# A change to a kernel

A Trainium2 kernel in raw Bass. Each change is traced through the code before it is run; then its result is given, and at the end why.

## The inputs

From the reference program:

~~~python
D_MODEL = 1024
BATCH = 1
SEQ = 256
DEPTH = 2
CHUNK = 64
D_FF = 4096
LN_EPS = 1e-5
NORM_EPS = 1e-6
H_A = 4
DK_A = 128
DV_A = 128
CONV_K = 4
A_QK = H_A * DK_A
A_V = H_A * DV_A
H_B = 4
D_B = 128
B_PREV = 8
REL_CLIP = 128
B_W = H_B * D_B
H_C = 8
HKV_C = 2
G_C = H_C // HKV_C
D_C = 64
WINDOW = 128
C_PREV = WINDOW // CHUNK
C_Q = H_C * D_C
C_KV = HKV_C * D_C
N_BRANCH = 3
IN_SPLITS = (A_QK, A_QK, A_V, H_A, H_A, A_V, B_W, B_W, B_W, C_Q, C_KV, C_KV)
D_IN = sum(IN_SPLITS)
N_EVEN = (DEPTH + 1) // 2
N_ODD = DEPTH // 2
EPS = 1e-6
ROPE_THETA = 10000.0
D_FF_2 = -(-(8 * D_MODEL) // (3 * 256)) * 256
CONV_WIDTH = D_MODEL // 2
POOL_WIDTH = D_MODEL - CONV_WIDTH
POOL_WINDOWS = (2, 4, 8, 16)
POOL_GROUP = POOL_WIDTH // len(POOL_WINDOWS)
SHORT_CONV_K = 3
EVEN_IN = 3 * CONV_WIDTH + POOL_WIDTH
HEAD_DIM = 64
NSA_WIDTH = D_MODEL // 2
NSA_HEADS = NSA_WIDTH // HEAD_DIM
NSA_KV_GROUPS = 2
GROUP_SIZE = NSA_HEADS // NSA_KV_GROUPS
KV_WIDTH = NSA_KV_GROUPS * HEAD_DIM
def setup_inputs(seed=0):
    out = dict(first_inputs(seed))
    for name, value in second_inputs(seed + 1).items():
        if name != "x":
            out[name + "_2"] = value
    return out
def setup_inputs(seed=0):
    import zlib
    import numpy as np
    out = dict(_drawn_inputs(seed))
    spreads = {}
    factors = {'b_in': 8.0,
     'a_log': 3.249,
     'gdn_norm_g': 8.0,
     'rel_bias': 8.0,
     'sinks': 8.0,
     'b_gate': 8.0,
     'q_norm_2': 8.0,
     'k_norm_2': 8.0,
     'cmp_pos_2': 6.027,
     'conf_dw_b_2': 7.311,
     'conf_ln_g_2': 4.925,
     'conf_ln_b_2': 8.0}
    for name, (base, spread) in spreads.items():
        noise = np.random.default_rng([zlib.crc32(name.encode()), seed]).standard_normal(out[name].shape)
        drawn = base * np.exp(spread * noise) if base else spread * noise
        out[name] = jnp.asarray(drawn.astype(out[name].dtype))
    for name, factor in factors.items():
        out[name] = (out[name] * factor).astype(out[name].dtype)
    return out
~~~

## The kernel

This version passes the check below. Parts that the changes do not touch are left out, as marked.

~~~python
from contextlib import ExitStack
from itertools import product
import numpy as np
import concourse.bass as bass
from concourse import mybir
ALU = mybir.AluOpType
ACT = mybir.ActivationFunctionType
AX = mybir.AxisListType.X
F = mybir.dt.float32
R = mybir.dt.float32r
P = 128
T = 256
# ... lines 13 to 59 left out
    before = np.where((i >= 64) & (j < 64), -NEG, abs(P + i - j))
# ... lines 61 to 79 left out
HALVES = [slice(0, 64), slice(64, P)]
CROSSED = [(HALVES[0], HALVES[1]), (HALVES[1], HALVES[0])]
QUADRANTS = [(r, r) for r in HALVES] + CROSSED
def csl(g):
    return slice(g * 64, g * 64 + 64)
def tsl(t):
    return slice(t * P, t * P + P)
# ... lines 87 to 97 left out
    def up(self, *events, by=1):
        self.count += by
        for event in events:
            self.value[event] = self.count
        return self.handle, by
class Signals:
    COMPUTE = [
# ... lines 105 to 115 left out
        "odd_v", "odd_a", "odd_g",
# ... lines 117 to 142 left out
        self.slots, self.after = [slot], after
        self.h, self.l = self.hi_out, self.lo_out = [self.part(v) for v in slot]
    def place_mixed(self, slot, after, mixed):
        self.slots, self.after, self.mixed = self.slots + [slot], self.after + after, mixed
# ... lines 147 to 152 left out
class Tiles:
    def __init__(self, nc, a, ctx):
# ... lines 155 to 168 left out
        self.PS = ctx.enter_context(nc.psum_tensor("PS", [P, 8, 512], F))
# ... lines 170 to 175 left out
        def at(kb, name, shape, dt=F):
# ... lines 177 to 182 left out
            return tile[tuple(slice(None) for _ in shape)]
# ... lines 184 to 262 left out
    def odd_tiles(self, at):
# ... lines 264 to 280 left out
        self.VCB = at(29.5, "VCB", [P, 4, 2, 64])
# ... lines 282 to 348 left out
class Program:
# ... lines 350 to 352 left out
    def wait_ge(self, name, event):
        sig = self.s[name]
        value = sig.value[event] if self.counted else 0
        if self.passed.get(name, 0) < value:
            self.passed[name] = value
            self.e.wait_ge(sig.handle, value)
# ... lines 359 to 361 left out
    def nothing(self, *args):
        pass
    begin = prepare = load_x = load = mix = cut = vectors = turn = turn_split = load_gb = load_rg = store = stored = nothing
    rows_part = cols_part = kv_part = residual = residual_last = keep_stats = norm_stats = norm_apply = rms_stats = nothing
    seven_part = seven_mix = seven_split = seven_ends = nothing
    tile_part = half_sum = silu_sum = hidden_sum = hidden_split = silu_gate = hidden = rel_begin = value_b = key_query = query_c = kv_out = kv_swap = kv_swapped = nothing
    decays_begin = decays_exp = decays_log = decays = z_gate = z_inputs = conv_in = conv_first = conv_taps = conv_silu = nothing
    scores = scores_c = sinks = alibi = softmax_max = softmax_exp = softmax_end = att_scale = att_turn = att_turned = att_out = out_hi = out_lo = nothing
    gate_bias = gate = branch_out = branch_a_out = gate_a = nothing
    gate_sums = gate_summed = gd_diag = gd_factors = gd_rows = gd_decay = gd_turn = gd_keys = gd_values = gd_products = gd_lower = gd_attend = nothing
    gd_flip = gd_flipped = gd_base = level_mask = level_first = level_mid = level_second = level_add = nothing
    gd_apply = gd_applied = gd_state = gd_new = gd_out = gd_update = gd_sum = gd_norm = nothing
    even_begin = pooled = mixed = convolved = even_values = channels = even_part = nothing
    odd_begin = load_w1 = odd_kv = odd_win = rotate = rotate_norms = keys_out = windows = odd_gate = odd_up = clear_vcb = nothing
    conv_out = conv_shift = conv_weights = conv_taps4 = conv_sum = paired = odd_q = cmp_hidden = cmp_turn = cmp_out = features = keys_double = nothing
    cmp_norm = cmp_keys = cmp_scores = cmp_probs = cmp_probs_turn = odd_scores = odd_max = odd_scale = odd_turn = odd_out = nothing
    conf_turn = conf_norm = conf_back = nothing
class TensorProgram(Program):
# ... lines 380 to 403 left out
    def rows_part(self, u, k0, t, parts, x, first, last):
        k = self.k
        self.wait_ge("lo", u.n)
        for kk in range(u.nk):
# ... lines 408 to 410 left out
            for off, width, bks in parts:
                if st:
                    self.emptied(bks[t])
                cs = slice(off, off + width)
# ... lines 415 to 435 left out
    def seven_part(self, u, kt, hs, bks, qs, x, first, last):
# ... lines 437 to 444 left out
        left, right = slice(0, 256), slice(256, 512)
# ... lines 446 to 570 left out
    def gd_products(self, l, j0, j1, b):
# ... lines 572 to 575 left out
        for g in range(8):
            for c, r in enumerate(HALVES):
                cols = slice(P * (g // 4) + 64 * c, P * (g // 4) + 64 * c + 64)
# ... lines 579 to 684 left out
    def conv_taps4(self, j, p, b):
        k = self.k
        self.wait_ge("odd_g", ("dg", 2 * j + p // 4))
# ... lines 688 to 690 left out
        for q in range(4):
            r = slice(32 * q, 32 * q + 32)
# ... lines 693 to 697 left out
    def paired(self, n, b):
        k = self.k
        self.wait_ge(f"d_pair{2 * n}", "landed")
        self.wait_ge(f"d_pair{2 * n + 1}", "landed")
        self.emptied(b)
        for g in range(2):
            ins = self.e.transpose(k.PS[:, b.n, tsl(g)], k.PRS[:, n, g].rearrange("p b d -> p (b d)"), k.ident)
        ins.then_inc(*self.s["mm"].up(b.full))
# ... lines 706 to 723 left out
    def features(self, kind, t, b):
        k = self.k
        if kind == "k":
            self.wait_ge("odd_g", ("kd", t))
# ... lines 728 to 754 left out
    def cmp_scores(self, bks):
# ... lines 756 to 761 left out
        for n in range(8):
            for par, b in enumerate(bks):
                r = slice(64 * par, 64 * par + 64)
# ... lines 765 to 795 left out
    def odd_out(self, I, b):
# ... lines 797 to 801 left out
        self.wait_ge("odd_a", ("vcb", 3))
        parts = [(x, kt) for x in range(2) for kt in range(t + 1)] + [None]
        for part, n in ([(part, n) for part in parts for n in range(2)] if t else
                        [(part, n) for n in range(2) for part in parts]):
            h = I.hs[n]
            if part is None:
                self.wait_ge("odd_a", "ptc")
                v, p = k.VCB[:, h // 2, h // 4, :], k.PTC[:, 2 * t + h % 2, :]
# ... lines 810 to 827 left out
class ScalarProgram(Program):
# ... lines 829 to 837 left out
    def cut(self, u):
# ... lines 839 to 842 left out
        if u.seven:
            self.wait_ge("mix", (u.n, "t4"))
            self.e.activation(u.hi_out, raw, ACT.Copy).then_inc(*self.s["hi"].up((u.n, "w")))
            self.e.activation(u.h2, u.mixed.rearrange("p k n -> p (k n)"), ACT.Copy).then_inc(*self.s["hi"].up(u.n))
            return
        self.e.activation(u.hi_out, raw, ACT.Copy).then_inc(*self.s["hi"].up(u.n))
    def turn_split(self, b, hi, lo, event):
        n = hi.shape[1]
        self.wait_ge("mm", b.full)
        self.e.activation(hi, self.k.PS[:, b.n, 0:n * P].rearrange("p (k n) -> p k n", k=n),
                          ACT.Copy).then_inc(*self.s["turn_hi"].up(event))
# ... lines 854 to 877 left out
    def half_sum(self, f, seq, sl, n, part, j, b, free):
        self.wait_each(free)
        self.wait_ge("mm", b.full)
        self.e.activation(f[2 + part][:, n, j * T:j * T + T], self.k.PS[:, b.n, 0:T],
                          ACT.Copy).then_inc(*self.s["ffn_a"].up((seq, sl, n, part, j)))
# ... lines 883 to 885 left out
    def hidden_split(self, f, seq, sl, n, event):
        kt = 4 * sl + 2 * n
        self.wait_ge("ffn_v", (seq, sl, n))
        self.e.activation(f[0][:, kt:kt + 2, :], f[3][:, n, :].rearrange("p (k n) -> p k n", k=2),
                          ACT.Copy).then_inc(*self.s["turn_hi"].up(event))
    def seven_split(self, f, hs, seq, sl, n, event):
        self.wait_ge("ffn_v", (seq, sl, n, "s4"))
        w = hs[0].shape[1]
        self.e.activation(hs[0], f[2][:, n, 0:w * P].rearrange("p (k n) -> p k n", k=w), ACT.Copy).then_inc(*self.s["turn_hi"].up(event))
    def seven_ends(self, seq, half, qs, q, scale, x_ready):
        self.wait_ge("mm", qs[0].full)
        self.e.activation(q, self.k.PS[:, qs[0].n, 0:256], ACT.Copy).then_inc(*self.s["ffn_a"].up((seq, "q1", half)))
# ... lines 898 to 911 left out
    def att_turned(self, A, b):
        n = len(A.blocks) * P
        self.wait_ge("mm", b.full)
        self.e.activation(A.pt[:, 0:n], self.k.PS[:, b.n, 0:n], ACT.Copy).then_inc(*self.s["att_a"].up((A.id, "pt")))
    def out_hi(self, event, b, nt, t0, t, hi, lo, rows=slice(0, P)):
        src = self.k.PS[rows, b.n, 0:nt * P].rearrange("p (k n) -> p k n", k=nt)
        self.wait_ge("mm", b.full)
        self.e.activation(hi[rows, t0:t0 + nt, tsl(t)], src, ACT.Copy).then_inc(*self.s["turn_hi"].up(event))
# ... lines 920 to 939 left out
    def conv_first(self, l, j):
        k = self.k
        self.wait_ge("proj_a", (l, "q", j))
        self.e.activation(k.QX[:, j, :], k.QP[:, j, 3:259], ACT.Copy,
# ... lines 944 to 963 left out
    def gd_flipped(self, l, n, to, b):
        k = self.k
        self.wait_ge("mm", b.full)
        self.e.activation(k.WF[to], k.PS[:, b.n, :], ACT.Copy).then_inc(*self.s["gdn_a"].up((l, to)))
    def level_mid(self, l, n, b, bx):
        k = self.k
        self.wait_ge("mm", b.full)
        self.e.activation(k.WF["PW"][:, 0:256], k.PS[:, b.n, 0:256], ACT.Copy)
        for r, to in CROSSED:
            ins = self.e.activation(k.WF["PW"][r, 256:512], k.PS[to, bx.n, 256:512], ACT.Copy)
        ins.then_inc(*self.s["gdn_a"].up((l, "pw", n)))
    def gd_applied(self, l, ub, wb):
        k = self.k
        for t in range(2):
            self.wait_ge("mm", ub[t].full)
            self.e.activation(k.W["UU"][:, 4 * t:4 * t + 4, :], k.PS[:, ub[t].n, :].rearrange("p (h n) -> p h n", h=4),
                              ACT.Copy).then_inc(*self.s["gdn_a"].up((l, "uu", t)))
        for c in range(2):
            self.wait_ge("mm", wb[c].full)
            self.e.activation(k.W["WT"][:, c], k.PS[:, wb[c].n, :].rearrange("p (g n) -> p g n", g=8),
                              ACT.Copy).then_inc(*self.s["gdn_a"].up((l, "wt", c)))
# ... lines 985 to 1006 left out
    def mixed(self, g, b):
        k = self.k
        self.wait_ge("mm", b.full)
        self.e.activation(k.YTH[:, 4 + g, :], k.PS[:, b.n, 0:T], ACT.Copy,
                          scale=k.vec["pool_scale"][:, g:g + 1]).then_inc(*self.s["even_a"].up(("yh", 4 + g)))
    def even_values(self, t, b):
        k = self.k
        self.wait_ge("mm", b.full)
        self.e.activation(k.RV[:, t, :], k.PS[:, b.n, :], ACT.Copy).then_inc(*self.s["even_a"].up(("rv", t)))
    def channels(self, t, b):
        k = self.k
        self.wait_ge("mm", b.full)
        self.wait_ge("even_g", "vp_pad")
        self.e.activation(k.VP[:, :, 16 + t * P:16 + t * P + P], k.PS[:, b.n, :].rearrange("p (k n) -> p k n", k=4),
                          ACT.Copy).then_inc(*self.s["even_a"].up(("vp", t)))
    def even_part(self, part, j, b):
        k = self.k
        if part == 1:
            self.wait_ge("mm", b.full)
            self.e.activation(k.CG[:, j, :], k.PS[:, b.n, 0:T], ACT.Copy).then_inc(*self.s["even_a"].up(("cg", j)))
        if part == 0:
            self.wait_ge("even_v", ("y", j))
            self.e.activation(k.YTH[:, j, :], k.YC[:, j, :], ACT.Copy).then_inc(*self.s["even_a"].up(("yh", j)))
    def odd_kv(self, t, b):
        k = self.k
        pv = k.PS[:, b.n, :].rearrange("p (x g d) -> p x g d", x=4, d=64)
        self.wait_ge("mm", b.full)
        self.e.activation(k.RT[t][:, 12:14, :], pv[:, 0], ACT.Copy)
        self.e.activation(k.VV[:, 2, t, :], k.PS[:, b.n, 128:256], ACT.Copy)
        self.e.activation(k.RT[t][:, 8:10, :], pv[:, 2], ACT.Copy)
        self.e.activation(k.VV[:, 0, t, :], k.PS[:, b.n, 384:512], ACT.Copy).then_inc(*self.s["odd_a"].up(("kv", t)))
    def odd_win(self, t, b):
        k = self.k
        self.wait_ge("mm", b.full)
        self.e.activation(k.RT[t][:, 10:12, :], k.PS[:, b.n, 0:128].rearrange("p (g d) -> p g d", d=64), ACT.Copy)
        self.e.activation(k.VV[:, 1, t, :], k.PS[:, b.n, 128:256], ACT.Copy)
        self.e.activation(k.SX[:, 256 + 24 * t:280 + 24 * t], k.PS[:, b.n, 256:280],
                          ACT.Sigmoid).then_inc(*self.s["odd_a"].up(("win", t), ("vv", t)))
    def rotate_norms(self, kind, h0, h1):
        k = self.k
        ms = k.MS[:, 0:24].rearrange("p (t h) -> p t h", t=2)[:, :, h0:h1]
        for t in range(2):
            self.wait_ge("odd_a", ("win", t) if kind == "k" else ("rq", t))
            self.e.activation(k.RO[t][:, h0:h1, :], k.RT[t][:, h0:h1, :],
                              ACT.Square).then_inc(*self.s["odd_a"].up(("rsq", kind, t)))
        self.wait_ge("odd_v", ("rsum", kind, 1))
        self.wait_ge("const_v", "eps")
        self.e.activation(ms, ms, ACT.Sqrt, bias=k.eps[1e-6], scale=1.0 / 64).then_inc(*self.s["odd_a"].up(("rroot", kind)))
    def odd_gate(self, j, b):
        k = self.k
        self.wait_ge("mm", b.full)
        self.e.activation(k.SGC[:, j, :], k.PS[:, b.n, 0:T], ACT.Tanh, scale=0.5).then_inc(*self.s["odd_a"].up(("sg", j)))
    def conv_sum(self, j0, b):
        k = self.k
        self.wait_ge("mm", b.full)
        self.wait_ge("vec", 2)
        for j in (j0, j0 + 1):
            self.e.activation(k.ZA[:, j, :], k.PS[:, b.n, j % 2 * T:j % 2 * T + T], ACT.Identity, scale=0.5,
                              bias=k.vec["conf_b"][:, j:j + 1]).then_inc(*self.s["odd_a"].up(("za", j)))
    def odd_q(self, t, b):
        k = self.k
        self.wait_ge("mm", b.full)
        self.e.activation(k.RT[t][:, 0:8, :], k.PS[:, b.n, :].rearrange("p (h d) -> p h d", d=64),
                          ACT.Copy).then_inc(*self.s["odd_a"].up(("rq", t)))
    def cmp_hidden(self, b):
        k = self.k
        self.wait_ge("mm", b.full)
        self.e.activation(k.G1, k.PS[:, b.n, 0:256], ACT.Gelu_apprx_tanh).then_inc(*self.s["odd_a"].up("g1"))
    def cmp_turn(self, b):
        k = self.k
        self.wait_ge("mm", b.full)
        for m in range(2):
            self.e.activation(k.GH[:, m], k.PS[:, b.n, tsl(m)].rearrange("p (g i) -> p g i", g=4)
                              .unsqueeze(2).to_broadcast([P, 4, 4, 32]), ACT.Copy).then_inc(*self.s["odd_a"].up(("gh", m)))
    def features(self, kind, t, b):
        k = self.k
        dst = k.KTT if kind == "k" else k.QTT
        self.wait_ge("mm", b.full)
        self.e.activation(dst[:, :, tsl(t)], k.PS[:, b.n, :].rearrange("p (k n) -> p k n", k=4),
                          ACT.Copy).then_inc(*self.s["odd_a"].up(("qkt", kind, t)))
# ... lines 1087 to 1103 stand in the diff
        self.e.activation(k.KCT, k.PS[:, b.n, 0:256].rearrange("p (g n) -> p g n", g=2)[:, :, 0:32],
                          ACT.Copy).then_inc(*self.s["odd_a"].up("kct"))
    def cmp_scores(self, bks):
        k = self.k
        self.wait_ge("odd_v", "cdiff")
        self.e.activation(k.PCM, k.PCM, ACT.Exp, scale=0.125).then_inc(*self.s["odd_a"].up("cexp"))
    def cmp_probs_turn(self, b):
        k = self.k
        self.wait_ge("mm", b.full)
        self.e.activation(k.PTC, k.PS[:, b.n, :].rearrange("p (m n) -> p m n", m=4), ACT.Copy).then_inc(*self.s["odd_a"].up("ptc"))
    def odd_turn(self, I, i, blocks, b):
        k = self.k
        c0 = i * 512
        self.wait_ge("mm", b.full)
        self.e.activation(I.pt[:, c0:c0 + 512], k.PS[:, b.n, :], ACT.Copy).then_inc(*self.s["odd_a"].up((I.id, "pt", i)))
    def conf_norm(self, t):
        k = self.k
        o = 44 + 8 * t
        self.wait_ge("odd_v", ("aggr", t))
        self.wait_ge("const_v", "eps")
        self.e.activation(k.ST[:, o:o + 1], k.ST[:, o + 7:o + 8], ACT.Sqrt, bias=k.eps[1e-6],
                          scale=1.0).then_inc(*self.s["odd_a"].up(("croot", t)))
    def conf_back(self, t, b):
        k = self.k
        self.wait_ge("mm", b.full)
        for j in range(4):
            ins = self.e.activation(k.ZS[:, j, tsl(t)], k.PS[:, b.n, tsl(j)], ACT.Silu,
                                    bias=k.vec["conf_lb"][:, j:j + 1], scale=k.vec["conf_lg"][:, j:j + 1])
        ins.then_inc(*self.s["odd_a"].up(("zs", t)))
        self.wait_ge("odd_a", ("zs", t))
        self.e.activation(k.OTH[:, 4:8, tsl(t)], k.ZS[:, :, tsl(t)], ACT.Copy).then_inc(*self.s["turn_hi"].up(("conf", t)))
class VectorProgram(Program):
    def begin(self):
        k = self.k
        self.e.memset(k.ST[:, 60:61], 1e-5)
        self.e.memset(k.ST[:, 62:63], 4e-5)
        self.e.memset(k.ST[:, 61:62], 1e-6).then_inc(*self.s["const_v"].up("eps"))
    def mix(self, u, mixed, free):
        k = self.k
        raw = u.raw(k)
        b11, b12, b21, b22 = [raw[:, m, c] for m in range(2) for c in (slice(0, 256), slice(256, 512))]
        t2, t3, t4 = [mixed[:, m, :] for m in range(3)]
        self.wait_ge(u.landed, u.n)
        self.wait_each(free)
        up = self.s["mix"].up
        self.e.tensor_tensor(t3, b22, b12, ALU.subtract).then_inc(*up((u.n, "t3")))
        self.wait_ge("mix", (u.n, "t3"))
        self.e.tensor_tensor(b12, b12, b11, ALU.subtract).then_inc(*up((u.n, "t1")))
        self.wait_ge("mix", (u.n, "t1"))
        self.e.tensor_tensor(t2, b22, b12, ALU.subtract).then_inc(*up((u.n, "t2")))
        self.wait_ge("mix", (u.n, "t2"))
        self.e.tensor_tensor(t4, b21, t2, ALU.subtract).then_inc(*up((u.n, "t4")))
    def cut(self, u):
        raw = u.raw(self.k)
        if u.seven:
            self.wait_ge("hi", (u.n, "w"))
            self.e.tensor_tensor(u.lo_out, raw, u.hi_out.bitcast(F), ALU.subtract).then_inc(*self.s["lo"].up((u.n, "w")))
            self.wait_ge("hi", u.n)
            self.wait_ge("mix", (u.n, "t4"))
            self.e.tensor_tensor(u.l2, u.mixed.rearrange("p k n -> p (k n)"), u.h2.bitcast(F),
                                 ALU.subtract).then_inc(*self.s["lo"].up(u.n))
            return
        self.wait_ge("hi", u.n)
        self.e.tensor_tensor(u.lo_out, raw, u.hi_out.bitcast(F), ALU.subtract).then_inc(*self.s["lo"].up(u.n))
    def vectors(self, g, b):
        k = self.k
        r, c0 = k.staged[g]
        self.wait_ge("mm", b.full)
        self.e.tensor_copy(k.VEC[:, c0:c0 + r], k.PS[:, b.n, 0:r]).then_inc(*self.s["vec"].up(g))
    def turn_split(self, b, hi, lo, event):
        n = hi.shape[1]
        self.wait_ge("turn_hi", event)
        self.e.tensor_tensor(lo, self.k.PS[:, b.n, 0:n * P].rearrange("p (k n) -> p k n", k=n), hi.bitcast(F),
                             ALU.subtract).then_inc(*self.s["turn_lo"].up(event))
    def residual(self, seq, half, t, b, scale, x_ready):
        k = self.k
        xs = k.X[:, t, half * 512:half * 512 + 512]
        self.wait_ge("mm", b.full)
        self.wait_each(x_ready)
        self.e.scalar_tensor_tensor(out=xs, in0=xs, scalar=scale, in1=k.PS[:, b.n, :], op0=ALU.mult,
# ... lines 1184 to 1203 left out
    def norm_apply(self, seq, t, gb):
# ... lines 1205 to 1208 left out
        for half in range(2):
            hs = slice(half * 512, half * 512 + 512)
# ... lines 1211 to 1220 left out
    def rms_stats(self, seq, t, rg, x_half):
# ... lines 1222 to 1227 left out
        for half in range(2):
            hs = slice(half * 512, half * 512 + 512)
# ... lines 1230 to 1247 left out
        up = self.s["ffn_v"].up
# ... lines 1249 to 1264 left out
        up = self.s["ffn_v"].up
# ... lines 1266 to 1368 left out
    def out_lo(self, event, b, nt, t0, t, hi, lo, rows=slice(0, P)):
# ... lines 1370 to 1375 left out
        up = self.s["gdn_v"].up
# ... lines 1377 to 1389 left out
        up = self.s["gdn_v"].up
# ... lines 1391 to 1402 left out
        up = self.s["gdn_v"].up
# ... lines 1404 to 1443 left out
        up = self.s["gdn_v"].up
# ... lines 1445 to 1468 left out
    def gd_keys(self, l, t, b):
        k = self.k
        g4 = slice(4 * t, 4 * t + 4)
# ... lines 1472 to 1477 left out
    def gd_values(self, l, t, b):
        k = self.k
        g4 = slice(4 * t, 4 * t + 4)
# ... lines 1481 to 1543 left out
    def gd_sum(self, l, t, ba, bb):
# ... lines 1545 to 1547 left out
        r = slice(0, P) if t else HALVES[1]
# ... lines 1549 to 1555 left out
    def gd_norm(self, l, t):
        k = self.k
        up = self.s["gdn_v"].up
        g4 = slice(4 * t, 4 * t + 4)
# ... lines 1560 to 1586 left out
    def gate_a(self, l, half, t, b):
        k = self.k
        hs = slice(half * 512, half * 512 + 512)
# ... lines 1590 to 1593 left out
    def branch_a_out(self, l, half, t, b):
        k = self.k
        hs = slice(half * 512, half * 512 + 512)
# ... lines 1597 to 1660 left out
    def rotate_norms(self, kind, h0, h1):
        k = self.k
        up = self.s["odd_v"].up
# ... lines 1664 to 1673 left out
        self.wait_ge("odd_g", "nw")
# ... lines 1675 to 1678 left out
    def rotate(self, kind, t, h0, h1):
        k = self.k
        up = self.s["odd_v"].up
        cos = heads(k.CO[:, C_COS + 32 * t:C_COS + 32 * t + 32], h1 - h0)
        sin = heads(k.CO[:, C_SIN + 32 * t:C_SIN + 32 * t + 32], h1 - h0)
        x1, x2 = k.RT[t][:, h0:h1, 0:32], k.RT[t][:, h0:h1, 32:64]
        y1, y2 = k.RO[t][:, h0:h1, 0:32], k.RO[t][:, h0:h1, 32:64]
        if kind == "c":
            self.wait_ge("odd_a", ("kv", t))
        else:
            self.wait_ge("odd_v", ("rn", kind, t))
        self.wait_ge("d_const", "landed")
        self.e.tensor_tensor(y1, x1, cos, ALU.mult).then_inc(*up(("y1", kind, t)))
        self.e.tensor_tensor(y2, x2, cos, ALU.mult).then_inc(*up(("y2", kind, t)))
        if t:
            self.wait_ge("odd_v", ("ro", kind, 0))
        self.e.tensor_tensor(k.TM[0][:, h0:h1], x2, sin, ALU.mult).then_inc(*up(("ta", kind, t)))
        self.e.tensor_tensor(k.TM[1][:, h0:h1], x1, sin, ALU.mult).then_inc(*up(("tb", kind, t)))
        self.wait_ge("odd_v", ("ta", kind, t))
        self.e.tensor_tensor(y1, y1, k.TM[0][:, h0:h1], ALU.subtract).then_inc(*up(("y1s", kind, t)))
        self.wait_ge("odd_v", ("tb", kind, t))
        self.e.tensor_tensor(y2, y2, k.TM[1][:, h0:h1], ALU.add).then_inc(*up(("ro", kind, t)))
    def odd_up(self, j, b):
# ... lines 1702 to 1704 left out
        self.wait_ge("odd_g", "zc_pad")
        self.e.scalar_tensor_tensor(out=k.ZC[:, j, 30:30 + T], in0=k.SGC[:, j, :], scalar=1.0, in1=k.PS[:, b.n, 0:T],
                                    op0=ALU.add, op1=ALU.mult).then_inc(*self.s["odd_v"].up(("zc", j)))
    def paired(self, n, b):
        k = self.k
        base_ = k.PS[:, b.n, 0:256]
        src = bass.AP(base_.tensor, base_.offset, [list(base_.ap[0]), [1, 16], [P, 2], [8, 15]])
        po = k.vec["cmp_pos"][:, 16 * n:16 * n + 16].unsqueeze(2).unsqueeze(3).to_broadcast([P, 16, 2, 15])
        self.wait_ge("mm", b.full)
        self.wait_ge("odd_g", ("fb0", n))
        self.e.tensor_tensor(k.FB[n][:, :, :, 0:15], src, po, ALU.add).then_inc(*self.s["odd_v"].up(("fb", n)))
    def cmp_norm(self, b):
        k = self.k
        up = self.s["odd_v"].up
        kr = k.PS[:, b.n, 0:128].rearrange("p (g d) -> p g d", g=2)
        ms, kn = k.MS[:, 24:26], k.KCN[:, :, 0, :]
        self.wait_ge("odd_a", "ksq")
# ... lines 1722 to 1725 left out
        self.e.tensor_tensor(kn, kr, over(ms, 64), ALU.mult).then_inc(*up("kn0"))
        self.wait_ge("odd_v", "kn0")
# ... lines 1728 to 1733 left out
        up = self.s["odd_v"].up
# ... lines 1735 to 1748 left out
        up = self.s["odd_v"].up
# ... lines 1750 to 1783 left out
    def odd_scale(self, I):
        k = self.k
        h0 = I.hs[0]
        for A in I.views:
            self.wait_ge("att_a", (A.id, "exp"))
        self.e.reciprocal(I.rc, I.sum).then_inc(*self.s["odd_v"].up((I.id, "rec")))
        self.wait_ge("odd_v", (I.id, "rec"))
        rc = I.rc.rearrange("p (a b) -> p a b", b=2)
        if I.t:
            self.e.tensor_tensor(rc, rc, k.GA[:, 1, h0:h0 + 2, 1:3], ALU.mult).then_inc(*self.s["odd_v"].up((I.id, "rc")))
        else:
            for x in range(2):
                ins = self.e.tensor_tensor(rc[:, x, :], rc[:, x, :], k.GA[:, 0, h0:h0 + 3:2, 1 + x], ALU.mult)
            ins.then_inc(*self.s["odd_v"].up((I.id, "rc")))
        self.wait_ge("odd_v", (I.id, "rc"))
        for i, A in enumerate(I.views):
            self.e.tensor_tensor(A.pv, A.pv, over(A.rc, I.nk), ALU.mult).then_inc(*self.s["odd_v"].up((I.id, "p", i)))
# ... lines 1801 to 1805 left out
        up = self.s["odd_v"].up
# ... lines 1807 to 1820 left out
class GpsimdProgram(Program):
    def begin(self):
        k = self.k
        self.e.memset(k.STG[2][96:128, :], 0.0).then_inc(*self.s["odd_g"].up("last_tap"))
        for n, (g, dst, src) in enumerate(k.stage_loads):
            self.wait_ge("hi", 11 + n // 2)
            if g == 2:
                self.wait_ge("odd_g", "last_tap")
# ... lines 1829 to 1923 left out
    def odd_begin(self):
# ... lines 1925 to 1930 left out
        self.e.tensor_copy(k.NW[:, 10:12, :], heads(kn[:, 64:128], 2)).then_inc(*self.s["odd_g"].up("nw"))
    def odd_win(self, t, b):
        k = self.k
        if t == 0:
            self.wait_ge("odd_a", ("kv", 1))
            self.e.memset(k.ZC[:, :, 0:30], 0.0)
            self.e.memset(k.ZC[:, :, 30 + T:], 0.0).then_inc(*self.s["odd_g"].up("zc_pad"))
# ... lines 1938 to 1947 left out
    def windows(self):
# ... lines 1949 to 1956 left out
        for n in range(2):
            self.e.memset(k.FB[n], 0.0).then_inc(*self.s["odd_g"].up(("fb0", n)))
    def keys_double(self):
        k = self.k
        for t in range(2):
            self.wait_ge("odd_v", ("ro", "k", t))
            self.e.tensor_copy(k.KD2[:, t], k.RO[t][:, 8:12, :].unsqueeze(2).to_broadcast([P, 4, 2, 64])).then_inc(
                *self.s["odd_g"].up(("kd", t)))
    def clear_vcb(self):
        self.wait_ge("mm", "hidden")
        self.e.memset(self.k.VCB, 0.0).then_inc(*self.s["odd_g"].up("vcb0"))
    def conv_out(self, half):
        k = self.k
        self.wait_ge("odd_v", ("zc", 2 * half + 1))
        self.wait_ge("odd_g", "zc_pad")
# ... lines 1972 to 1982 left out
    def conv_weights(self, n):
# ... lines 1984 to 1993 left out
        ins.then_inc(*self.s["odd_g"].up(("dg", n)))
class SyncProgram(Program):
    def load_x(self, t, half):
        hs = slice(512 * half, 512 * half + 512)
# ... lines 1998 to 2014 left out
class Item:
# ... lines 2016 to 2023 left out
    def rows(self, h):
        return slice(64 * (h % 2), 64 * (h % 2) + 64)
# ... lines 2026 to 2037 left out
class Walk:
# ... lines 2039 to 2127 left out
    def drop(self, b, *events):
        self.banks.append((b.n, list(events)))
# ... lines 2130 to 2703 left out
                more = not (t and c)
                b = self.bank() if more else None
                bb = self.bank() if c else None
                e.gd_out(l, t, c, bb, b)
                if more:
                    e.gd_update(l, t, c, b)
                    self.drop(b, ("gdn_v", (l, "state", 2 * t + c)))
                    fill(2)
            e.gd_sum(l, t, ba, bb)
            self.drop(ba, ("gdn_v", (l, "of", t)))
            self.drop(bb, ("gdn_v", (l, "o", t)))
        e.gd_norm(l, 1)
        ot[0] = self.turn_hl(lambda i: k.WF["O0"][:, tsl(i)], 4, 0, *k.OH["a"], 0, [[("gdn_v", (l, "gated", 0))]])
        fill(4)
        ot[1] = self.turn_hl(lambda i: k.WF["O1"][:, tsl(i)], 4, 1, *k.OH["a"], 0, [[("gdn_v", (l, "gated", 1))]])
    def mixer_even(self):
        k, e = self.k, self.e
        w = self.a["w_in_even_2"][0]
        e.even_begin(self.x_done[0] + self.x_done[1])
        todo = []
        def channels(t):
            b = self.bank()
            e.channels(t, b)
            self.drop(b, ("even_a", ("vp", t)))
        def mixed(g):
            b = self.bank()
            e.mixed(g, b)
            self.drop(b, ("even_v", ("yl", 4 + g)))
        bks = [self.bank(), self.bank()]
        run(self.rows(w, 8, 1536, [(0, 512, bks)], self.x, first_n=4))
        for t in range(2):
            e.even_values(t, bks[t])
            self.drop(bks[t], ("even_a", ("rv", t)))
        todo += [lambda: channels(0), lambda: channels(1)]
        for j in range(4):
            todo.append(lambda j=j: e.pooled(j))
            if j:
                todo.append(lambda j=j: mixed(j - 1))
        todo.append(lambda: mixed(3))
        for part in (1, 2, 0):
            bks = [self.bank() for _ in range(4)]
            for _ in self.cols(w, 512 * part, 4, bks, self.x):
                for _ in range(2):
                    if todo:
                        todo.pop(0)()
            for j in range(4):
                e.even_part(part, j, bks[j])
                self.drop(bks[j], (("even_v", ("y", j)), ("even_a", ("cg", j)), ("even_v", ("cv", j)))[part])
                if part == 2:
                    todo.append(lambda j=j: e.convolved(j))
        y = Operand(k.YTH, k.YTL, lambda kt, t: [("even_v", ("yl", kt))])
        run(self.out_rows(self.a["w_out_even_2"][0], 8, y, 1.0, None, [4, 6, 0, 2]))
    def mixer_odd(self):
        k, e = self.k, self.e
        w = self.a["w_in_odd_2"][0]
        parts = [(n, c) for n in range(2) for c in range(4)]
        x_done = self.x_done[0] + self.x_done[1]
        def load_w1():
            if parts:
                e.load_w1(*parts.pop(0), x_done)
        self.end_slots()
        for _ in range(2):
            load_w1()
        e.odd_begin()
        def project(c0, wd, first_n=2):
            bks = [self.bank(), self.bank()]
            run(self.rows(w, 8, c0, [(0, wd, bks)], self.x, first_n=first_n))
            return bks
        bks = project(512, 512, 4)
        for t in range(2):
            e.odd_kv(t, bks[t])
            self.drop(bks[t], ("odd_a", ("kv", t)))
        for _ in range(3):
            load_w1()
        for t in range(2):
            e.rotate("c", t, 12, 14)
            e.keys_out(t)
        load_w1()
        bks = project(1024, 280)
        for t in range(2):
# ... lines 2784 to 2795 stand in the diff
            self.drop(b, ("odd_v", ("fb", n)))
        def features(kind, t):
            b = self.bank()
            e.features(kind, t, b)
            self.drop(b, ("odd_a", ("qkt", kind, t)))
        def hidden():
            b = self.bank()
            e.cmp_hidden(b)
            self.drop(b, ("odd_a", "g1"))
            e.prepare(ACT.Sqrt)
        def hidden_turn():
            b = self.bank()
            e.cmp_turn(b)
            self.drop(b, ("odd_a", ("gh", 1)))
        def compressed_rows():
            b = self.bank()
# ... lines 2812 to 2824 stand in the diff
            e.odd_q(t, bks[t])
            self.drop(bks[t], ("odd_a", ("rq", t)))
        e.rotate_norms("q", 0, 8)
        bks = [self.bank() for _ in range(4)]
        beside = [lambda: e.rotate("q", 0, 0, 8), lambda: e.rotate("q", 1, 0, 8), hidden,
                  lambda: (e.clear_vcb(), features("k", 0), features("k", 1)), hidden_turn, lambda: features("q", 0),
                  compressed_rows, e.nothing]
        for _ in self.cols(w, 1816, 4, bks, self.x, steps=2):
            beside.pop(0)()
        features("q", 1)
        compressed_keys()
        for j in range(4):
            e.odd_gate(j, bks[j])
            self.drop(bks[j], ("odd_a", ("sg", j)))
        for n in range(2):
            e.conv_weights(n)
        turned, done = set(), {0: [], 1: []}
        later = {"q1": False}
        def compressed():
            bks = [self.bank(), self.bank()]
            e.cmp_scores(bks)
            for b in bks:
                self.drop(b, ("odd_v", "cs"))
            yield
            yield
            e.cmp_probs()
# ... lines 2851 to 2856 stand in the diff
            yield
        def item(n, t, hs):
            while any(ROOM[m] == ROOM[n] and m not in turned for m in range(n)) or ROOM[n] and not later["q1"]:
                yield
            I = Item(k, n, t, hs)
            bb = [self.bank() for _ in range(t + 1)]
            e.odd_scores(I, bb)
            I.views = []
            for i, b in enumerate(bb):
                nh = 2 if t else 4
                A = Attention((I.id, i), t, list(range(nh)), I.nk,
                              I.pv[:, :, i] if t else I.pv.rearrange("p x h n -> p (x h) n"), I.at[i], 0.125)
                A.soft, A.soft_ready = k.PS[:, b.n, :].rearrange("p (h n) -> p h n", h=nh), [("mm", b.full)]
                I.views.append(A)
            yield
            e.odd_max(I, bb)
            yield
            for i, A in enumerate(I.views):
                e.softmax_exp(A)
# ... lines 2876 to 2883 stand in the diff
            for i in range(len(I.views)):
                b = self.bank()
                blocks = [(x, i, kt) for x in range(2) for kt in range(2)] if t else [(x, h, 0) for x in range(2) for h in range(2)]
                e.odd_turn(I, i, blocks, b)
                self.drop(b, ("odd_a", (I.id, "pt", i)))
            turned.add(n)
            if n == 5:
                self.load_rg(self.a["norm_ffn_2"][1:2, :], 88.25, [("odd_a", (("odd", 4), "pt", 1))])
            yield
            yield
            b = self.bank()
            e.odd_out(I, b)
            turned.add(("out", n))
            yield
            for half in (e.out_hi, e.out_lo):
                half(I.id, b, 1 if t else 2, hs[0] // 2, t, k.OTH, k.OTL, slice(0, P) if t else I.rows(hs[0]))
            self.drop(b, ("turn_lo", I.id))
            done[t].append(("turn_lo", I.id))
            yield
        def convolve():
            for j in range(4):
                if j % 2 == 0:
                    b = self.bank()
                for p in range(8):
                    e.conv_taps4(j, p, b)
                    if p % 4 == 3 and 2 * j + p // 4 + 2 < 8:
                        e.conv_weights(2 * j + p // 4 + 2)
                    if p == 7 and j % 2:
                        e.conv_sum(j - 1, b)
                        self.drop(b, ("odd_a", ("za", j)))
                    yield
        def conformer(t):
            b = self.bank()
            e.conf_turn(t, b)
            e.conf_norm(t)
            self.drop(b, ("odd_v", ("zn", t)))
            yield
            yield
            b = self.bank()
            e.conf_back(t, b)
            self.drop(b, ("odd_a", ("zs", t)))
            yield
        def upper():
            for half in range(2):
                bks = [self.bank(), self.bank()]
                for n, _ in enumerate(self.cols(w, 1304 + 256 * half, 2, bks, self.x)):
                    if n == 3:
                        for j in range(2):
                            e.odd_up(2 * half + j, bks[j])
                            self.drop(bks[j], ("odd_v", ("zc", 2 * half + j)))
                        e.conv_out(half)
                        e.conv_shift(half)
                    yield
        y = self.out_odd(Operand(k.OTH, k.OTL, lambda kt, t: done[t] if kt < 4 else [("turn_lo", ("conf", t))]))
        items = [item(n, t, hs) for n, (t, hs) in enumerate(
            [(0, [0, 2]), (0, [4, 6]), (0, [1, 3]), (0, [5, 7]), (1, [0, 1]), (1, [2, 3]), (1, [4, 5]), (1, [6, 7])])]
        gens = [(1, items[0]), (1, compressed()), (2, items[1]), (2, items[2]), (3, items[3]), (3, items[4]), (3, items[5]),
                (3, items[6]), (3, items[7])]
        up, conv, live, tick, ticks = upper(), convolve(), [], 0, 0
        outs = 0
        while gens or live or conv:
            while gens and tick >= gens[0][0]:
                tick = 0 if gens[0][0] else tick
                live.append(gens.pop(0)[1])
            tick += 1
            ticks += 1
            if ticks == 4:
                later["q1"] = True
            live = [g for g in live if next(g, self) is not self]
            if up:
                if next(up, self) is self:
                    up = None
            elif conv:
                for _ in range(2):
                    if conv and next(conv, self) is self:
                        conv = None
                        live += [conformer(0), conformer(1)]
            elif outs < 4 and len(done[0]) == 4 or outs < 8 and len(done[1]) == 4:
                outs += 1
                next(y)
# ... lines 2964 to 3100 left out
~~~

## The check

Each version is built for the chip and then run in the instruction-level simulator with its race detector on. The run must end, and the outputs must be finite and agree with the reference within bounds. A version can fail by a data race, a semaphore race, a deadlock, NaN or inf, wrong values, a read of memory that it has not written, or a refusal by the build. The simulator fills memory that was never written with NaN and refuses most reads of bytes that still belong to an earlier tile. The race detector takes semaphore waits and drains, with what follows from them, as order. Queue order serves between TensorE's matmuls and transposes, except in the row-tile case below; on another engine it does not order a compute instruction's write after an earlier compute instruction's read, whatever the distance. It also counts as data races, when nothing orders them, two engines on one PSUM bank and 32-partition quadrant, reads included; two matmuls from different row tiles of one tiling mode into one bank and quadrant; and two Pool instructions in which different Q7 cores both read or both write the same 16 partitions, the cores being counted from each operand's start partition. A wait on an engine's compute instruction covers its earlier compute instructions. Most reads of SBUF or PSUM bytes last written under another tensor's name are refused, padding included.

## Change 1, to the kernel above

~~~diff
--- before.py
+++ after.py
@@ -1087,17 +1087,18 @@
     def cmp_out(self, b):
         k = self.k
         self.wait_ge("mm", b.full)
-        self.wait_ge("odd_g", "vcb0")
-        for i in range(4):
-            r = slice(32 * i, 32 * i + 32)
-            self.e.activation(k.VCB[r, i], k.PS[r, b.n, 128:256].rearrange("p (g d) -> p g d", g=2),
-                              ACT.Copy).then_inc(*self.s["odd_a"].up(("vcb", i)))
         kr = k.PS[:, b.n, 0:128].rearrange("p (g d) -> p g d", g=2)
         ms = k.MS[:, 24:26]
         self.e.activation(k.KCN[:, :, 0, :], kr, ACT.Square).then_inc(*self.s["odd_a"].up("ksq"))
         self.wait_ge("odd_v", "ksum")
         self.wait_ge("const_v", "eps")
         self.e.activation(ms, ms, ACT.Sqrt, bias=k.eps[1e-6], scale=1.0 / 64).then_inc(*self.s["odd_a"].up("kroot"))
+        self.wait_ge("odd_v", "kn0")
+        self.wait_ge("odd_g", "vcb0")
+        for i in range(4):
+            r = slice(32 * i, 32 * i + 32)
+            self.e.activation(k.VCB[r, i], k.PS[r, b.n, 128:256].rearrange("p (g d) -> p g d", g=2),
+                              ACT.Copy).then_inc(*self.s["odd_a"].up(("vcb", i)))
     def cmp_keys(self, b):
         k = self.k
         self.wait_ge("mm", b.full)
@@ -2784,12 +2785,13 @@
             e.odd_win(t, bks[t])
             self.drop(bks[t], ("odd_a", ("win", t)))
         e.rotate_norms("k", 8, 12)
-        for t in range(2):
-            e.rotate("k", t, 8, 12)
         e.windows()
         for _ in range(2):
             load_w1()
-        e.keys_double()
+        def rotated_keys(t):
+            e.rotate("k", t, 8, 12)
+            if t:
+                e.keys_double()
         def paired(n):
             b = self.bank()
             e.paired(n, b)
@@ -2812,13 +2814,14 @@
             e.cmp_out(b)
             e.cmp_norm(b)
             e.prepare(ACT.Tanh)
-            self.drop(b, ("odd_a", "ksq"), ("odd_v", "kn0"))
+            self.drop(b, ("odd_a", ("vcb", 3)), ("odd_v", "kn0"))
         def compressed_keys():
             b = self.bank()
             e.cmp_keys(b)
             self.drop(b, ("odd_a", "kct"))
         bks = [self.bank(), self.bank()]
-        beside = [e.nothing] * 6 + [lambda: paired(0), lambda: paired(1)]
+        beside = [e.nothing, lambda: rotated_keys(0), e.nothing, lambda: rotated_keys(1), e.nothing, e.nothing,
+                  lambda: paired(0), lambda: paired(1)]
         for _ in self.rows(w, 8, 0, [(0, 512, bks)], self.x):
             beside.pop(0)()
         for t in range(2):
@@ -2851,6 +2854,7 @@
             yield
             while not later["q1"]:
                 yield
+            yield
             b = self.bank()
             e.cmp_probs_turn(b)
             self.drop(b, ("odd_a", "ptc"))
@@ -2876,8 +2880,8 @@
                 self.drop(bb[i], ("att_a", (A.id, "exp")))
             if n == 7:
                 e.prepare(ACT.Sqrt)
+            e.odd_scale(I)
             yield
-            e.odd_scale(I)
             yield
             while n >= 2 and ("out", n - 2) not in turned:
                 yield
~~~

### Trace

1. The diff, hunk by hunk.
 - `cmp_out` (Scalar): the four VCB copies move from before `ksq` to after `kroot` and gain a wait on `odd_v` `kn0`. This touches PSUM bank b, VCB, KCN and MS[24:26].
 - `mixer_odd`: both `rotate("k", t, 8, 12)` calls and `keys_double` leave their place around `windows` for a helper `rotated_keys`. This touches RT, RO, TM, KD2.
 - `compressed_rows`: bank b is dropped on `("vcb", 3)` and `kn0` instead of `ksq` and `kn0`.
 - `beside` for the q projection is refilled.
 - `compressed`: one more `yield` precedes `cmp_probs_turn`.
 - `item`: `odd_scale` moves ahead of one `yield`.

2. Can Scalar's new wait on `kn0` close a cycle? Scalar issues ksq, waits ksum, issues kroot, waits kn0, then issues vcb 0..3. Vector waits `ksq` first, and kn0 multiplies by `over(ms, 64)`, whose root is kroot. All of that precedes the wait on Scalar. Lines 1722 to 1725 are left out; from the printed operands, nothing up to kn0 needs VCB. `vcb0` comes from Pool after `mm` `hidden`, which was issued earlier. No cycle appears.

3. Does the new order put two engines on bank b? Vector reads `kr` from PSUM for kn0. The Trainium skill's PSUM page counts a Scalar read with a Vector read on one bank and quadrant as a collision. ksq is finished before Vector passes `wait_ge("odd_v"...)`'s partner `wait_ge("odd_a", "ksq")`, and the VCB reads start only after `self.wait_ge("odd_v", "kn0")`. The two sets of reads are disjoint in time. Later Vector lines of `cmp_norm` are partly left out.

4. Is b released early? The last Scalar read is now vcb 3, and the drop names `("odd_a", ("vcb", 3))`; ksq is earlier on that semaphore. kn0 covers Vector. Retaining `ksq` would have been short.

5. Readers of VCB: `odd_out` waits `("vcb", 3)` by name, so its renumbered count follows. The memset of VCB precedes through `vcb0`. The ksq write no longer has the vcb0 wait ahead of it; what did that wait bring? It gave Pool up to `clear_vcb`. `mm` b.full follows `features("k", ...)` on TensorE, which waits `("kd", t)`, so ksq is still behind keys_double, and `hidden` is earlier on mm as well.

6. Key rotation: `rows` gives eight trips. The list holds nothing, k0, nothing, k1, nothing, nothing, paired 0, paired 1, eight entries. Trip 1 pops nothing, trip 4 pops k1 plus `keys_double`, trip 8 pops paired 1. `keys_double` waits `("ro", "k", t)`, written in trips 2 and 4. The k features come only during the later `cols`.

7. Do moved rotations meet q's buffers? k uses heads 8:12 of RT, RO and TM; `odd_q` writes RT heads 0:8, q rotation uses 0:8, c used 12:14. For t = 1, TM is guarded by the wait on `("ro", "k", 0)`. The input wait `("rn", "k", t)` belongs to `rotate_norms`, issued before. Disjoint ranges settle it.

8. Pool order: windows, the two `load_w1`, then keys_double, as before. The inner lines of `windows` and `load_w1` are left out, so whether they wait on a rotation is not visible.

9. Is `ptc` now produced after its reader in queue order? Rounds by hand, taking item 0 to enter without a ROOM delay: round 2 item 0 scores; 3 max, and cmp_scores; 4 exp with scale, ticks = 4 sets q1; 5 idle, and cmp_probs; 6 item 0 turn, compressed takes the added yield; 7 item 0 idle, cmp_probs_turn; 8 `odd_out`. The producer is one round ahead. A delayed item 0 only widens that. Item 1 starts in round 5 and reaches odd_out in round 11.

10. `odd_scale` early: it waits `(A.id, "exp")` for each view, issued just before, and exp depends on `odd_max` a round earlier. The yield count is unchanged, so `odd_turn` stays in its round and waits nothing new. The definition of GA is left out, and with it which write fills it; if Vector wrote it, the wait on `rec` covers earlier Vector work; if Pool did in odd_win, scores reach it through kd. Item reuse of pv remains behind `turned`, and for rooms shared by items that chain runs through the transposes, exp and then the reciprocal.

11. Weighing: no certain fault is met. The riskiest new access is Scalar's late VCB read of the bank Vector also reads, closed by the added `kn0` wait, with the drop on vcb 3 closing reuse. Remaining doubt lies in left-out waits of `windows` and in memory placement. The forecast is a pass.

Verdict before the run: it passes the check (chance of passing: 84 in 100).

### Result

The version passed the check.

## Why change 1 passed

A near version failed with a data race:

~~~text
PsumBankConflict: PSUM bank conflict (core 0): DVE READ(PS) and the earlier Activation READ(PS) both use PSUM bank 1, partitions 0-31, and nothing orders them: the earlier instruction is Activation instruction #1510 and engine DVE is only synchronized with Activation instructions through #1509.
Prior Instruction I-5239 : ACT Activation wait:S[s_odd_g]>=8 out=[dt.float32@VCB_195_set:[[512, 32], [1, 128]]] in=[dt.float32@PS_set+640:[[4096, 32], [1, 128]], 0, 1, 0] func=ActivationFunctionType.Copy  update:S[s_odd_a]++1
[cut]
~~~

From that version to this one:

~~~diff
--- before.py
+++ after.py
@@ -1094,4 +1094,5 @@
         self.wait_ge("const_v", "eps")
         self.e.activation(ms, ms, ACT.Sqrt, bias=k.eps[1e-6], scale=1.0 / 64).then_inc(*self.s["odd_a"].up("kroot"))
+        self.wait_ge("odd_v", "kn0")
         self.wait_ge("odd_g", "vcb0")
         for i in range(4):
~~~

The easiest place to break was bank b in `compressed_rows`. Vector multiplies `kr` (columns 0:128) into `kn` after the root, while Scalar copies columns 128:256 of the same bank into VCB. The change moves those copies from before `ksq` to after `kroot`, which is where Vector reads. The check's rule counts two engines on one bank and quadrant, reads included; the PSUM page says the same, even for disjoint columns.

`self.wait_ge("odd_v", "kn0")` keeps the two apart. In the old order Vector's wait on `ksq` also covered the earlier copies. In the new order it covers none of them.

The near version lacks only that line. Its message names Activation #1510, which waits `S[s_odd_g]>=8`, reads `PS_set+640` (bank 1, column 128) and writes `VCB_195_set` on 32 partitions: the first VCB copy. DVE is synchronized only through #1509, likely `kroot`, so the DVE read is likely the `kn0` multiply.

The added wait closes no visible cycle, since the printed operands of `kn0` need `kroot` and nothing from VCB. The drop on `("vcb", 3)` plus `kn0` covers the last printed reads by both engines.

The trace in hindsight. The forecast was right. Step 3 decided it: it named the collision between Scalar and Vector reads and closed it with the `kn0` wait; step 4 closed the bank's reuse. Recounted: `beside` has eight entries for eight trips. In step 9, with no ROOM delay, item 0 scores in round 2, `cmp_probs_turn` falls in round 7 and `odd_out` in round 8; item 1 starts in 5 and reaches `odd_out` in 11.

Step 8 left the waits in `windows` and `load_w1` open, and step 10 guessed at GA's writer and at the room-reuse chain; those waits, GA's definition and parts of that chain are left out. The pass settles those doubts for this checked build only, as it does the unseen lines of `cmp_norm`. The chip was not run.

To carry over. When one engine's PSUM reads are moved past a handshake with another engine that reads the same bank, check that the other engine's last read is waited for, even on disjoint columns, and that the bank's release names the new last reader.
